# A change to a kernel

A Trainium2 kernel in Tile. Each change is traced through the code before it is run; then its result is given, and at the end why.

## The inputs

From the reference program:

~~~python
D_MODEL = 1024
BATCH = 1
SEQ = 1024
DEPTH = 1
N_META = 16
SSD_HEAD_DIM = 64
SSD_INNER = D_MODEL
SSD_HEADS = SSD_INNER // SSD_HEAD_DIM
SSD_GROUPS = 2
SSD_STATE = 128
SSD_CONV = 4
CHUNK = 128
SB_HEAD_DIM = 64
SB_WIDTH = D_MODEL
SB_HEADS = SB_WIDTH // SB_HEAD_DIM
Q_BLOCK = 128
MIX_WIDTH = SSD_INNER + SB_WIDTH
D_FF = 256 * ((8 * D_MODEL // 3 + 255) // 256)
FFN_CONV = 3
EPS = 1e-6
XBC_WIDTH = SSD_INNER + 2 * SSD_GROUPS * SSD_STATE
OFF_Z = 0
OFF_XBC = OFF_Z + SSD_INNER
OFF_DT = OFF_XBC + XBC_WIDTH
OFF_Q = OFF_DT + SSD_HEADS
OFF_K = OFF_Q + SB_WIDTH
OFF_V = OFF_K + SB_WIDTH
IN_COLS = OFF_V + SB_WIDTH
D_MIX = D_MODEL
NORM_EPS = 1e-6
GLA_HEADS = 4
GLA_DK = 64
GLA_DV = 128
GLA_KW = GLA_HEADS * GLA_DK
GLA_VW = GLA_HEADS * GLA_DV
GLA_GATE_RANK = 16
GLA_TAU = 16.0
GLA_CHUNK = 64
RWKV_HEAD = 64
RWKV_W = D_MIX - GLA_VW
RWKV_HEADS = RWKV_W // RWKV_HEAD
RWKV_DECAY_RANK = 64
RWKV_A_RANK = 64
RWKV_GN_EPS = 64e-5
GLA_IN = sum(GLA_SPLITS)
def setup_inputs(seed=0):
    out = dict(first_inputs(seed))
    for name, value in second_inputs(seed + 1).items():
        if name != "x":
            out[name + "_2"] = value
    return out
def setup_inputs(seed=0):
    import zlib
    import numpy as np
    out = dict(_drawn_inputs(seed))
    spreads = {}
    factors = {'ssd_conv_b': 5.757,
     'ffn_conv_b': 8.0,
     'gla_gate_bias_2': 5.15,
     'gla_norm_w_2': 4.399,
     'rwkv_w_up_2': 5.16,
     'rwkv_a0_2': 6.796,
     'rwkv_k_k_2': 15.944,
     'rwkv_k_a_2': 3.761,
     'rwkv_ln_w_2': 4.801,
     'rwkv_ln_b_2': 22.3}
    for name, (base, spread) in spreads.items():
        noise = np.random.default_rng([zlib.crc32(name.encode()), seed]).standard_normal(out[name].shape)
        drawn = base * np.exp(spread * noise) if base else spread * noise
        out[name] = __import__('jax').numpy.asarray(drawn.astype(out[name].dtype))
    for name, factor in factors.items():
        out[name] = (out[name] * factor).astype(out[name].dtype)
    return out
~~~

## The kernel

This version passes the check below. Parts that the changes do not touch are left out, as marked.

~~~python
from contextlib import ExitStack
import numpy as np
import concourse.bass as bass
import concourse.tile as tile
from concourse import mybir
F32 = mybir.dt.float32
F32R = mybir.dt.float32r
AF = mybir.ActivationFunctionType
ALU = mybir.AluOpType
PSUM = bass.MemoryType.PSUM
D = 1024
SEQ = 1024
META = 16
L = META + SEQ
SKIP = 14
NY = L - SKIP
KD = 8
NT = 9
TW = 114
T0 = 128
GW = 342
# ... lines 22 to 24 left out
TOFF = [0] + [T0 + TW * i for i in range(NT - 1)]
TLEN = [T0] + [TW] * (NT - 1)
PIECES = [(0, 356), (356, 342), (698, 342)]
PN = [(0, 342), (342, 342), (684, 342)]
PQ = [(0, 340), (340, 342), (682, 342)]
BLOCKS = {356: 4, 342: 3, 340: 4}
# ... lines 31 to 38 stand in the diff
def _vec(name, n):
    global NVEC
    VECS[name] = (NVEC, n)
    NVEC += n
for _n, _c in (
    ("mix_pre_g", 8), ("ssd_norm_g", 8), ("sb_norm_g", 8), ("mix_post_g", 8),
# ... lines 45 to 49 left out
    ("ln_w", 4), ("ln_b", 4), ("gla_b", 2), ("gla_g", 1),
# ... lines 51 to 70 left out
class K:
    def __init__(self, ctx, tc, io, dump=None, stop=None):
        self.ctx, self.tc, self.nc, self.io = ctx, tc, tc.nc, io
        self.dump = dump or (lambda *a: None)
# ... lines 75 to 79 left out
    def t(self, pool, shape, tag, dt=F32, bufs=None):
        kw = {} if bufs is None else {"bufs": bufs}
        return pool.tile(list(shape), dt, tag=tag, name=self.nm(tag), **kw)
    def ps(self, tag):
        g = "mm" if tag == "mm" else "x"
        return self.pp.tile([128, 512], F32, tag=g, name=self.nm(tag), bufs=2 if g == "mm" else 6)
    def vec(self, name, i):
        return self.V[:, VECS[name][0] + i : VECS[name][0] + i + 1]
    def setup(self):
        ctx, tc, nc = self.ctx, self.tc, self.nc
        self.cp = ctx.enter_context(tc.tile_pool(name="cp", bufs=1))
        self.wp = ctx.enter_context(tc.tile_pool(name="wp", bufs=2))
# ... lines 92 to 97 left out
        self.ident = self.t(c, [128, 128], "ident")
# ... lines 99 to 110 left out
    def split(self, hi, lo, src):
        self.nc.scalar.activation(hi, src, AF.Copy)
        self.nc.vector.tensor_tensor(lo, src, hi.bitcast(F32), ALU.subtract)
    def weight(self, src, m=128, kd=KD, pool=None, tag="whi", tag2="wlo", bufs=2):
        nc = self.nc
        pool = pool or self.wp
        raw = self.t(self.wp, [128, kd, m], "wraw", bufs=WRAW)
        nc.sync.dma_start(out=raw, in_=src[:, :kd, :])
        hi = self.t(pool, [128, kd, m], tag, F32R, bufs=bufs)
        lo = self.t(pool, [128, kd, m], tag2, F32R, bufs=bufs)
        self.split(hi, lo, raw)
        return hi, lo
# ... lines 123 to 125 left out
    def mm3_g(self, out, w, xh, xl, cols):
        nc = self.nc
        wh, wl = w
# ... lines 129 to 135 left out
    def piece_g(self, w, i, evac, m=128, skip=0, tag="mm"):
        hi, lo = self.a[i]
        n = hi.shape[2] - (0 if i else skip)
        ps = self.ps(tag)
# ... lines 140 to 142 left out
        for _ in self.piece_g(*a, **k):
            pass
    def project_g(self, w, evac, m=128, skip=0, fine=False):
        for i in range(3):
            g = self.piece_g(w, i, evac, m, skip)
            if fine:
                yield from g
            else:
                for _ in g:
                    pass
            yield
    @staticmethod
    def robin(*gens):
        live = list(gens)
# ... lines 157 to 165 left out
    def weave(main, fill, rate):
        due = 0.0
        for _ in main:
# ... lines 169 to 172 left out
        for _ in fill:
            pass
    def rinv_c(self, pool, accs, nt, w, width, tag="ri_s"):
        nc = self.nc
        ps = self.ps("tr")
        for i in range(nt):
            for j, acc in enumerate(accs):
                nc.tensor.matmul(
                    ps[:w, i : i + 1], acc[:, i * w : (i + 1) * w], self.ones[:, 0:1],
                    start=j == 0, stop=j == len(accs) - 1,
                )
        s = self.t(pool, [128, 16], tag)
        v = self.t(self.cp, [128, 16], "ri_v")
        a = self.t(self.cp, [128, 16], "ri_a")
        v, s, a = (x[:w, :nt] for x in (v, s, a))
        nc.vector.tensor_scalar(v, ps[:w, :nt], 1.0 / width, EPS, ALU.mult, ALU.add)
        self.rsqrt(s, v, a)
        return s
    def rinv_b(self, pool, s):
        nc = self.nc
        w, nt = s.shape
        R = self.t(pool, [128, nt * w], "ri_R")
        per = 512 // w
        for j in range(0, nt, per):
            n = min(per, nt - j)
            pr = self.ps("tr")
            for i in range(n):
                nc.tensor.matmul(
                    pr[:, i * w : (i + 1) * w], s[:, j + i : j + i + 1].to_broadcast([w, 128]),
                    self.ident[:w, :w], start=True, stop=True,
                )
            nc.scalar.activation(R[:, j * w : (j + n) * w], pr[:, : n * w], AF.Copy)
        return R
    def rinv(self, pool, accs, nt, w, width):
        return self.rinv_b(pool, self.rinv_c(self.cp, accs, nt, w, width))
    def sumsq(self, pool, acc, src, first, eng=None):
# ... lines 209 to 211 left out
        else:
            sq = self.t(pool, list(acc.shape), "sq", bufs=1)
# ... lines 214 to 217 left out
    def normalise(self, pool, i, k, src, g, R):
        nc = self.nc
        hi, lo = self.a[i]
# ... lines 221 to 223 left out
    def norm_in(self, p):
        nc = self.nc
        slots = [("yg", 2), ("yg", 2), ("sz", 2), ("sz", 2), ("xdt", 1), ("xds", 1), ("prev", 1)]
        for i, (o, n) in enumerate(PIECES):
# ... lines 228 to 236 left out
            R = self.rinv(p, accs, nb, n // nb, D)
# ... lines 238 to 241 left out
    def ssd(self):
        nc, tc = self.nc, self.tc
        with ExitStack() as st:
            p1 = st.enter_context(tc.tile_pool(name="s1", bufs=1))
            p = st.enter_context(tc.tile_pool(name="s2", bufs=1))
            ident = self.ident
# ... lines 248 to 259 left out
            def conv_tile(j, out):
# ... lines 261 to 263 left out
                def ev(i, ps):
# ... lines 265 to 273 left out
            def bc(g, Bf, C):
# ... lines 275 to 278 left out
                for cs in ((0,), (1, 2, 3, 4), (5, 6, 7, 8)):
                    pt = self.ps("tr")
                    pc = self.ps("sc")
                    n = TLEN[cs[0]]
                    lo = SKIP if cs[0] == 0 else 0
# ... lines 284 to 306 left out
            pt = self.ps("tr")
# ... lines 308 to 319 left out
            pa = self.ps("tr")
            pe = self.ps("tr")
# ... lines 322 to 337 left out
                ph = self.ps("tr")
# ... lines 339 to 368 left out
            def process(hp):
# ... lines 370 to 373 left out
                for cs in ((0,), (1, 2, 3, 4), (5, 6, 7, 8)):
                    pt = self.ps("tr")
# ... lines 376 to 390 left out
                    pst = self.ps("tr")
# ... lines 392 to 408 left out
                        pb = self.ps("sc")
# ... lines 410 to 446 left out
    def attention(self):
        nc, tc = self.nc, self.tc
        with ExitStack() as st:
            p1 = st.enter_context(tc.tile_pool(name="t1", bufs=1))
            p = st.enter_context(tc.tile_pool(name="t2", bufs=1))
            ident = self.ident
# ... lines 453 to 456 left out
            def proj(hp):
                s2 = {}
                qkv[hp] = s2
                for a, nmx in enumerate("qk"):
                    w = self.weight(self.io["w_in"][W1_QKV + 3 * hp + a])
                    hi = self.t(p, [128, L], nmx + "h", F32R)
                    lo = self.t(p, [128, L], nmx + "l", F32R, bufs=2 if nmx == "k" else 1)
                    def ev(i, ps):
                        o, n = PIECES[i]
                        self.split(hi[:, o : o + n], lo[:, o : o + n], ps)
                    yield from self.project_g(w, ev, fine=True)
                    second = lo if nmx == "q" else hi
                    for b in range(2):
                        s = self.t(p, [128, L], f"s{nmx}{b}", F32R, bufs=2)
                        for half, src in ((b, hi), (1 - b, second)):
                            nc.sync.dma_start(
                                out=s[64 * half : 64 * half + 64, :].bitcast(F32), in_=src[64 * b : 64 * b + 64, :].bitcast(F32)
                            )
                        s2[nmx, b] = s
                s2["kl"] = lo
                w = self.weight(self.io["w_in"][W1_QKV + 3 * hp + 2])
                vf = self.t(p, [128, L], "vf")
                s2["v"] = vf
                def evv(i, ps):
                    o, n = PIECES[i]
                    nc.scalar.activation(vf[:, o : o + n], ps, AF.Copy)
                yield from self.project_g(w, evv, fine=True)
            units = [(b, g, q) for g in range(3) for q in range(g, -1, -1) for b in range(2)]
            held, pvs, carry, os, v2s = {}, {}, {}, {}, {}
            def values(hp):
                vf = qkv[hp]["v"]
                v2 = v2s[0] = self.t(p, [128, NT, 2, 128], "v2", F32R)
                for cs in ((0,), (1, 2, 3, 4), (5, 6, 7, 8)):
                    pt = self.ps("tr")
# ... lines 491 to 510 left out
                ps = self.ps("sc")
# ... lines 512 to 532 left out
            def turn(hp, u, k):
# ... lines 534 to 537 left out
                pt = self.ps("tr")
# ... lines 539 to 541 left out
                wh = self.t(p, [128, GW], "wh", F32R, bufs=WB)
                wl = self.t(p, [128, GW], "wl", F32R, bufs=WB)
                cs = slice(TW * i0, GW)
                self.split(wh[:n, cs], wl[:n, cs], pt[:n, cs])
                return wh, wl, n, j, cs
            def value(hp, u, k, w):
                b, g, q = u
                wh, wl, n, j, cs = w
# ... lines 550 to 563 left out
                if b == 1:
                    cs = slice(GW * g, GW * g + GW)
# ... lines 566 to 599 left out
            def norm_piece(i, src, r, g, rest=1):
                R = self.rinv_b(p, r)
# ... lines 602 to 608 left out
            def y_ssd():
                for i in range(3):
                    yield from norm_piece(i, self.d_yg, self.r_ssd[:, 3 * i : 3 * i + 3], "ssd_norm_g", Y_REST)
                def out(m):
                    w = self.weight(self.io["w_out"][0, m])
                    def ev(i, ps):
# ... lines 615 to 641 left out
            with tc.manual_schedule(engines={mybir.EngineType.PE}):
                due = 0.0
# ... lines 644 to 650 left out
    def load_act(self, pool, src, n, tag="ld", bufs=2):
        x = self.t(pool, [128, n], tag, bufs=bufs)
        self.nc.sync.dma_start(out=x, in_=src)
        return x
    def residual(self, pool, i, x, gname, R, res, dst, skip, gnext):
# ... lines 656 to 667 left out
        R = self.rinv(pool, accs, nb, n // nb, D)
# ... lines 669 to 673 left out
    def mix(self):
        nc, tc = self.nc, self.tc
        with tc.tile_pool(name="m1", bufs=1) as p, tc.tile_pool(name="m2", bufs=1) as p2:
# ... lines 677 to 701 left out
    def ffn(self):
        nc, tc = self.nc, self.tc
        p2 = [(512 * i, 512) for i in range(2)]
        with ExitStack() as st:
# ... lines 706 to 740 left out
            for ci, ch in enumerate(chunks):
# ... lines 742 to 748 left out
                def down(i, m, w, acc=None):
                    o, n = PQ[i]
                    wh, wl = w
# ... lines 752 to 768 left out
                def last(i):
                    n = PQ[i][1]
                    accs = [self.t(p, [128, n], f"pacc{j}") for j in range(2)]
                    for m in range(8):
                        if i == 0:
                            w = self.t(p_, [128, 2, nk, 128], slots[m][0], F32R, bufs=slots[m][1])
                            raw = self.t(self.wp, [128, nk, 128], "wraw", bufs=WRAW)
# ... lines 776 to 784 left out
                for i, (o, n) in enumerate(PQ):
# ... lines 786 to 788 left out
                    rest = self.residual(
                        p, i, f[i], "ffn_post_g", self.R, lambda m, s=slice(o, o + n): self.d_h1[m][:, s],
                        lambda m, s=slice(o, o + n): self.d_h2[m][:, s], 0, "norm_w_2",
                    )
                for _ in rest:
                    pass
    def layer2(self):
        nc, tc = self.nc, self.tc
        ident = self.ident
        with ExitStack() as st:
            pc = st.enter_context(tc.tile_pool(name="l2c", bufs=1))
            wua = self.t(pc, [128, 512], "wua")
            nc.sync.dma_start(out=wua, in_=self.io["w_ua"])
            gup = self.t(pc, [16, 256], "gup")
            nc.sync.dma_start(out=gup, in_=self.io["gate_up"])
            omu = self.t(pc, [128, 13], "omu")
            mu0 = VECS["mu"][0]
            nc.vector.tensor_scalar(omu, self.V[:, mu0 : mu0 + 13], -1.0, 1.0, ALU.mult, ALU.add)
            rst = self.t(pc, [128, 8, 64], "rst")
            nc.gpsimd.memset(rst, 1.0)
            nc.gpsimd.memset(rst[:, :, 0:1], 0.0)
# ... lines 810 to 814 left out
            nc.gpsimd.tensor_copy(id2[0:64, :], ident[0:64, 0:64])
            nc.gpsimd.tensor_copy(id2[64:128, :], ident[64:128, 64:128])
            msk = self.t(pc, [128, 128], "msk")
            for r in range(2):
                rows = slice(64 * r, 64 * r + 64)
                nc.gpsimd.tensor_copy(msk[rows, 0:64], self.tri[rows, 64 * r : 64 * r + 64])
                nc.gpsimd.tensor_tensor(msk[rows, 64:128], msk[rows, 0:64], id2[rows, :], ALU.subtract)
            xt0 = self.t(pc, [128, 8, 32], "xt0")
            nc.sync.dma_start(out=xt0, in_=self.io["xt0"])
            self.l2 = dict(xt0=xt0, wua=wua, gup=gup, omu=omu, rst=rst, bo=bo, id2=id2, msk=msk)
# ... lines 825 to 859 stand in the diff
                try:
                    next(g)
                except StopIteration:
                    return
            yield
    @staticmethod
    def multi(main, *sides):
        due = [0.0] * len(sides)
        for _ in main:
            for i, (g, rate) in enumerate(sides):
                due[i] += rate
                while due[i] >= 1.0:
                    due[i] -= 1.0
                    next(g, None)
    def need(self, *tiles):
        while not self.ready.issuperset(tiles):
            next(self.fill)
    def fills(self):
        nc = self.nc
        p = self.l2p
        d_u = self.d_u
        omu = self.l2["omu"]
        def raw(ti, fn=AF.Copy, m=128):
            dst = self.d_glr if ti is None else d_u[ti]
            w = self.weight(self.io["w_glr"] if ti is None else self.io["w_in2"][ti], m)
            def ev(i, ps):
                o, n = PQ[i]
# ... lines 887 to 893 stand in the diff
            last = [self.t(p, [128, 1], f"last{i}", bufs=2) for i in range(2)]
            mu = self.vec("mu", mi)
            def ev(i, ps):
                o, n = PQ[i]
                t = self.t(p, [128, GW], "fillt", bufs=1)
                nc.scalar.activation(t[:, :n], ps, AF.Copy, scale=omu[:, mi : mi + 1])
                x = self.t(p, [128, GW], "fill", bufs=2)
                nc.vector.scalar_tensor_tensor(x[:, 1:n], ps[:, 0 : n - 1], mu, t[:, 1:n], ALU.mult, ALU.add)
                if i < 2:
                    nc.vector.tensor_copy(last[i], ps[:, n - 1 : n])
                if i == 0:
                    nc.gpsimd.tensor_copy(x[:, 0:1], t[:, 0:1])
                else:
                    nc.vector.scalar_tensor_tensor(x[:, 0:1], last[i - 1], mu, t[:, 0:1], ALU.mult, ALU.add)
# ... lines 908 to 914 stand in the diff
            for ti in (17 + pr, 19 + pr, 21 + 2 * pr, 22 + 2 * pr):
                yield from raw(ti)
            for b in range(2):
                yield from raw(25 + 2 * pr + b, AF.Silu)
        yield from mixed(0, 12)
        for pr in range(4):
# ... lines 921 to 972 stand in the diff
            yield
        R = self.rinv(p, accs, 4, 128, D)
        yield
        for m in range(8):
            d = xs[m // 4][:, m % 4, :]
            nc.vector.scalar_tensor_tensor(d, d, self.vec("final_norm_w_2", m), R, ALU.mult, ALU.mult)
            nc.sync.dma_start(out=self.io["out"][m][:, s], in_=d)
            yield
    def rw_prep(self, p, job, J):
        nc = self.nc
        pr, hf = job
        L2 = self.l2
        ident, rst, bo, id2, msk, wua = self.ident, L2["rst"], L2["bo"], L2["id2"], L2["msk"], L2["wua"]
        NU, NCH, HT = 16, 8, 512
        T = lambda shape, tag, bufs=1: self.t(p, shape, tag, bufs=bufs)
        o = HT * hf
        hs = slice(o, o + HT)
        c3 = lambda x: x.rearrange("p (c t) -> p c t", t=64)
        self.need(0, 1 + 3 * pr, 2 + 3 * pr, 3 + 3 * pr)
        wa = T([128, HT], "wa")
        nc.sync.dma_start(out=wa, in_=self.d_u[0][:, hs])
        k0 = T([128, HT], "k0", RWB)
        r0 = T([128, HT], "r0", RWB)
        PRV = T([128, NCH, 192], "PRV")
        v3 = PRV[:, :, 128:192]
        nc.sync.dma_start(out=k0, in_=self.d_u[1 + 3 * pr][:, hs])
        nc.sync.dma_start(out=r0, in_=self.d_u[2 + 3 * pr][:, hs])
        nc.sync.dma_start(out=v3, in_=c3(self.d_u[3 + 3 * pr][:, hs]))
        lw = T([128, HT], "lw")
        a = T([128, HT], "a")
        for j, (dst, bias) in enumerate(((lw, "w0"), (a, "a0"))):
            ps = self.ps("sc")
            rows = slice(64 * j, 64 * j + 64)
# ... lines 1006 to 1010 left out
        D65 = T([128, NCH, 65], "D65")
        nc.gpsimd.memset(D65[:, :, 0:1], 1.0)
        nc.scalar.activation(D65[:, :, 1:65], c3(lw), AF.Exp)
        Di = T([128, NCH, 64], "Di")
        nc.scalar.activation(Di, c3(lw), AF.Exp, scale=-1.0)
        DC = T([128, NCH, 1], "DC", 2)
        nc.gpsimd.tensor_copy(DC, D65[:, :, 64:65])
        yield
        QC = T([128, NCH, 128], "QC")
        sq = T([128, HT], "mxt", 1)
        nc.scalar.activation(sq, k0, AF.Square, scale=self.vec("k_k", pr))
        pn = self.ps("tr")
        for i in range(4):
            nc.tensor.matmul(pn[:, 2 * i : 2 * i + 2], sq[:, 128 * i : 128 * i + 128], bo[:, 0:128:64], start=True, stop=True)
# ... lines 1025 to 1028 left out
        pk = self.ps("tr")
        for i in range(4):
            for b in range(2):
                nc.tensor.matmul(
                    pk[64 * b : 64 * b + 64, 128 * i : 128 * i + 128],
                    ss[:, 2 * i + b : 2 * i + b + 1].to_broadcast([128, 64]), ident, start=True, stop=True,
                )
        kk = T([128, HT], "lw")
        nc.vector.scalar_tensor_tensor(kk, k0, self.vec("k_k", pr), pk, ALU.mult, ALU.mult)
        t = T([128, HT], "mxt", 1)
        nc.vector.tensor_scalar(t, a, 1.0, self.vec("k_a", pr), ALU.subtract, ALU.mult)
        nc.vector.scalar_tensor_tensor(k0, t, 1.0, k0, ALU.add, ALU.mult)
        nc.vector.tensor_tensor(PRV[:, :, 64:128], c3(kk), D65[:, :, 0:64], ALU.mult)
        nc.vector.tensor_tensor(PRV[:, :, 0:64], c3(r0), D65[:, :, 1:65], ALU.mult)
        yield
# ... lines 1044 to 1050 stand in the diff
        for q in range(0, NU, 4):
            ps = self.ps("sc")
            for i in range(4):
                b, c = divmod(q + i, 8)
                rows = slice(64 * b, 64 * b + 64)
                nc.tensor.matmul(ps[:, 128 * i : 128 * i + 128], QC[rows, c, :], PRV[rows, c, 0:128], start=True, stop=True)
            p3 = ps.rearrange("p (u t) -> p u t", u=4)
            nc.vector.tensor_tensor(AB[:, q : q + 4, :], p3[:, :, 64:128], msk[:, None, 64:128].to_broadcast([128, 4, 64]), ALU.mult)
            nc.vector.tensor_tensor(SB[:, q : q + 4, 64:128], p3[:, :, 0:64], msk[:, None, 0:64].to_broadcast([128, 4, 64]), ALU.mult)
            yield
        dA = self.t(self.dr, [2, 32, NU, 32], "dA", bufs=2)
        XA = T([128, 32, 32], "XA", 2)
        for k in range(2):
            rows = slice(32 * k, 32 * k + 32)
            nc.sync.dma_start(out=dA[k], in_=AB[rows, :, 32 * k : 32 * k + 32])
            for g in range(4):
                nc.sync.dma_start(out=XA[64 * k + 16 * g : 64 * k + 16 * g + 16], in_=dA[k].rearrange("i u t -> u i t"))
        hat = QC
        nc.gpsimd.tensor_tensor(hat, QC, DC.to_broadcast([128, NCH, 128]), ALU.mult)
        RG = T([128, NCH, 128], "RG", 2)
        nc.gpsimd.tensor_tensor(
            RG[:, :, 0:64], id2[:, None, :].to_broadcast([128, NCH, 64]), DC.to_broadcast([128, NCH, 64]), ALU.mult
        )
        nc.gpsimd.tensor_copy(RG[:, :, 64:128], PRV[:, :, 0:64])
        nc.vector.scalar_tensor_tensor(r0, r0, self.vec("r_k", pr), k0, ALU.mult, ALU.mult)
        pbn = self.ps("sc")
        nc.tensor.matmul(pbn, bo, r0, start=True, stop=True)
        bv = T([128, NCH, 64], "bv", 2)
        nc.vector.tensor_tensor(bv, v3, c3(pbn), ALU.mult)
        yield
        for q in range(0, NU, 8):
            pa = self.ps("tr")
            pb = self.ps("tr")
# ... lines 1084 to 1091 left out
        for q in range(0, NU, 8):
            ps = self.ps("sc")
            for i in range(8):
                nc.tensor.matmul(ps[0:64, 64 * i : 64 * i + 64], AB[64:128, q + i, :], PBV[64:128, q + i, 0:64], start=True, stop=True)
            nc.scalar.activation(PBV[0:64, q : q + 8, 64:128], ps[0:64].rearrange("p (u t) -> p u t", u=8), AF.Copy)
            yield
        J.update(SB=SB, AB=AB, PBV=PBV, XA=XA, RG=RG, bv=bv)
    def rw_solve(self, p, J):
        nc = self.nc
        L2 = self.l2
        NU = 16
        T = lambda shape, tag, bufs=1: self.t(p, shape, tag, bufs=bufs)
        AB, XA = J["AB"], J["XA"]
        XT = T([128, 8, 32], "XT")
        nc.gpsimd.tensor_copy(XT, L2["xt0"])
        for i in range(31):
            n = i // 4 + 1
            sh = [128, n, 31 - i]
            xm = T([128, 8 * 31], "XM", 1)
            m_ = xm[:, : n * (31 - i)].rearrange("p (j t) -> p j t", j=n)
            nc.vector.tensor_tensor(
                m_, XA[:, i : i + 1, i + 1 :].to_broadcast(sh), XT[:, :n, i : i + 1].to_broadcast(sh), ALU.mult
            )
            d = XT[:, :n, i + 1 :]
            nc.vector.tensor_tensor(d, d, m_, ALU.subtract)
            if i % 3 == 2:
                yield
        dT = self.t(self.dr, [2, 32, NU, 32], "dT", bufs=2)
        TT = T([64, NU, 64], "TT")
        TZ = XA[0:64, 0:NU, :]
        nc.gpsimd.memset(TT[32:64, :, 0:32], 0.0)
        for k in range(2):
# ... lines 1124 to 1130 stand in the diff
        for i in range(NU):
            nc.tensor.matmul(ps[32:64, 32 * i : 32 * i + 32], AB[0:32, i, 32:64], TZ[0:32, i, :], start=True, stop=True)
        nc.scalar.activation(TZ[32:64], ps[32:64].rearrange("p (u t) -> p u t", t=32), AF.Copy)
        yield
        ps = self.ps("sc")
        for i in range(NU):
            nc.tensor.matmul(ps[0:32, 32 * i : 32 * i + 32], TZ[32:64, i, :], TT[32:64, i, 32:64], start=True, stop=True)
        nc.scalar.activation(TT[0:32, :, 32:64], ps[0:32].rearrange("p (u t) -> p u t", t=32), AF.Copy, scale=-1.0)
        yield
        J["TT"] = TT
    def rw_chain(self, p, job, J):
        nc = self.nc
        pr, hf = job
        ident = self.ident
        NU, NCH, HT = 16, 8, 512
        T = lambda shape, tag, bufs=1: self.t(p, shape, tag, bufs=bufs)
        hs = slice(HT * hf, HT * hf + HT)
        SB, AB, PBV, TT, RG, bv = (J[n] for n in ("SB", "AB", "PBV", "TT", "RG", "bv"))
        if hf == 0:
# ... lines 1150 to 1153 left out
        self.need(13 + pr)
        sg = T([128, HT], "sg")
        nc.sync.dma_start(out=sg, in_=self.d_u[13 + pr][:, hs])
        W = AB[0:64]
        for q in range(0, NU, 8):
            ps = self.ps("sc")
# ... lines 1160 to 1165 left out
            for z in range(2):
                p3 = ps[64 * z : 64 * z + 64].rearrange("p (u t) -> p u t", u=4)
                us_ = slice(q + 4 * z, q + 4 * z + 4)
                nc.scalar.activation(W[:, us_, :], p3[:, :, 0:64], AF.Copy)
                nc.vector.tensor_scalar(PBV[0:64, us_, 0:64], p3[:, :, 64:128], -1.0, None, ALU.mult)
            yield
        for q in range(0, NCH, 4):
            ps = self.ps("sc")
# ... lines 1174 to 1178 left out
            nc.vector.tensor_tensor(RG[:, q : q + 4, :], RG[:, q : q + 4, :], p3, ALU.subtract)
            yield
        Y = T([128, 4, 128], "Y")
        for c in range(NCH):
            Mn = T([128, 64], "M", 2)
            for b in range(2):
                ps = self.ps("sc")
                rows = slice(64 * b, 64 * b + 64)
                u_ = 8 * b + c
                nc.tensor.matmul(ps[:, 0:64], SB[:, u_, :], PBV[:, u_, 0:64], start=True, stop=False)
                nc.tensor.matmul(ps[:, 0:64], RG[rows, c, :], M[rows, :], start=False, stop=True)
# ... lines 1190 to 1196 stand in the diff
        nc.vector.tensor_reduce(mean, Y2, axis=mybir.AxisListType.X, op=ALU.add)
        nc.vector.tensor_scalar(mean, mean, 1.0 / 64, None, ALU.mult)
        nc.vector.tensor_tensor(Y2, Y2, mean[:, :, None].to_broadcast([128, 8, 64]), ALU.subtract)
        ysq = T([128, 8, 64], "yf")
        nc.scalar.activation(ysq, Y2, AF.Square)
        yield
        nc.vector.tensor_reduce(vv, ysq, axis=mybir.AxisListType.X, op=ALU.add)
        nc.vector.tensor_scalar(vv, vv, 1.0 / 64, 64e-5, ALU.mult, ALU.add)
        self.rsqrt(ss, vv, aa)
        nc.vector.tensor_tensor(Y2, Y2, ss[:, :, None].to_broadcast([128, 8, 64]), ALU.mult)
        yield
        pt = self.ps("tr")
        for i in range(4):
            nc.tensor.transpose(pt[:, 128 * i : 128 * i + 128], Y[:, i, :], ident)
        yf = T([128, HT], "yf")
        nc.scalar.activation(yf, pt, AF.Identity, scale=self.vec("ln_w", pr), bias=self.vec("ln_b", pr))
        nc.vector.tensor_tensor(yf, yf, bv.rearrange("p c t -> p (c t)"), ALU.add)
        nc.vector.tensor_tensor(yf, yf, sg, ALU.mult)
        nc.sync.dma_start(out=self.d_m[4 + pr][:, hs], in_=yf)
        self.dump(f"rw{pr}_{hf}", yf)
        yield
    def rsqrt(self, s, v, a):
        nc = self.nc
        nc.scalar.activation(s, v, AF.Sqrt)
        nc.vector.reciprocal(s, s)
        nc.vector.tensor_tensor(a, s, s, ALU.mult)
# ... lines 1223 to 1291 stand in the diff
                    c = 4 * h + i
# ... lines 1293 to 1339 stand in the diff
        e = self.t(pool, shape, "sp_e")
        u = self.t(pool, shape, "sp_u")
        nc.scalar.activation(e, x, AF.Abs)
        nc.scalar.activation(e, e, AF.Exp, scale=-1.0)
        nc.vector.tensor_scalar(u, e, 1.0, None, ALU.add)
        nc.vector.scalar_tensor_tensor(e, u, 1.0, e, ALU.subtract, ALU.subtract)
        nc.scalar.activation(u, u, AF.Ln)
        nc.vector.tensor_tensor(u, u, e, ALU.subtract)
        nc.vector.scalar_tensor_tensor(out, x, 0.0, u, ALU.max, ALU.add)
    def run(self):
# ... lines 1350 to 1353 left out
        self.d_h1 = self.t(self.dr, [8, 128, SEQ], "d_h1")
        self.d_m = self.t(self.dr, [8, 128, SEQ], "d_m")
        self.d_u = self.t(self.dr, [29, 128, SEQ], "d_u")
        self.d_x = self.t(self.dr, [8, 128, SEQ], "d_x")
        self.d_glr = self.t(self.dr, [16, SEQ], "d_glr")
        self.d_h2 = self.t(self.dr, [8, 128, SEQ], "d_h2")
# ... lines 1360 to 1365 left out
def tiles_of(w, cols):
    k = w.shape[0] // 128
# ... lines 1368 to 1386 left out
    a["w_out2"] = tiles_of(i["w_out_2"][0], range(0, D, 128))
# ... lines 1388 to 1412 left out
def build(arrays, make_dump=None, stop=None):
    import concourse.bacc as bacc
    nc = bacc.Bacc("TRN2", target_bir_lowering=False, num_devices=1)
    io = {n: nc.dram_tensor("in_" + n, list(v.shape), F32, kind="ExternalInput").ap() for n, v in arrays.items()}
    io["out"] = nc.dram_tensor("out_0", [KD, 128, SEQ], F32, kind="ExternalOutput").ap()
# ... lines 1418 to 1428 left out
~~~

## The check

Each version is built for the chip and then run in the instruction-level simulator with its race detector on. The run must end, and the outputs must be finite and agree with the reference within bounds. A version can fail by a data race, a semaphore race, a deadlock, NaN or inf, wrong values, a read of memory that it has not written, or a refusal by the build. The simulator fills memory that was never written with NaN and refuses most reads of bytes that still belong to an earlier tile. Tile gives a tile its slot at its first write; tiles of one tag take their slots in the order in which the code first writes them, while other ready work may be reordered; a deadlock over slots is found when the kernel is built.

## Change 1, to the kernel above

~~~diff
--- before.py
+++ after.py
@@ -31,8 +31,7 @@
 C_XBC, C_DT, C_Q, C_K, C_V = 1024, 2560, 2576, 3600, 4624
 VECS = {}
 NVEC = 0
-GLA_RATE, RW_RATE, FILL_RATE = 0.15, 0.9, 0.2
-RW_RATE2 = 0.4
+G0_RATE, G1_RATE, G2_RATE, R_RATE, R5_RATE, S_WAIT = 3.0, 2.0, 2.0, 1.4, 1.2, 8
 WRAW, WB, KPB, BTB = 2, 3, 9, 9
 RWB = 1
 A_RATE, Y_RATE, A_LAG, A_LAG2, A6_RATE, Y_REST = 0.667, 1.5, 4, 3, 1.2, 2
@@ -825,35 +824,56 @@
             self.l2p = pc
             self.ready, self.M, self.done = set(), None, 0
             self.fill = fill = self.fills()
-            with tc.tile_pool(name="gl", bufs=1) as p:
-                for pr in range(2):
-                    self.multi(self.gla(p, pr), (fill, GLA_RATE))
-            with tc.tile_pool(name="rw", bufs=1) as p:
-                jobs = [(pr, hf) for pr in range(4) for hf in range(2)]
-                J = [{} for _ in jobs]
-                prep = [self.rw_prep(p, j, x) for j, x in zip(jobs, J)]
-                solve = [self.rw_solve(p, x) for x in J]
-                chain = [self.rw_chain(p, j, x) for j, x in zip(jobs, J)]
-                self.multi(prep[0], (fill, 0.5))
-                for n in range(9):
-                    side = prep[n + 1] if n < 7 else iter(())
-                    if n == 8:
-                        for _ in fill:
-                            pass
-                        self.finish_w(p)
-                        side = self.finish(p, 0)
-                    self.multi(
-                        chain[n - 1] if n else solve[0], (solve[n] if 0 < n < 8 else iter(()), RW_RATE2),
-                        (side, RW_RATE), (fill, FILL_RATE),
-                    )
-                    if n < 8:
-                        for _ in solve[n]:
-                            pass
-                    self.done = n
-                    for _ in side:
+            with tc.manual_schedule(engines={mybir.EngineType.PE}):
+                with tc.tile_pool(name="gl", bufs=1) as p:
+                    G = [{}, {}]
+                    gate = [self.gla_gate(p, pr, G[pr]) for pr in range(2)]
+                    main = [self.gla_main(p, pr, G[pr]) for pr in range(2)]
+                    self.need(None, 17, 19)
+                    self.merge([(gate[0], 1)], G0_RATE)
+                    self.merge([(main[0], 60), (gate[1], 12)], G1_RATE)
+                    self.merge([(main[1], 60)], G2_RATE)
+                with tc.tile_pool(name="rw", bufs=1) as p:
+                    jobs = [(pr, hf) for pr in range(4) for hf in range(2)]
+                    J = [{} for _ in jobs]
+                    prep = [self.rw_prep(p, j, x) for j, x in zip(jobs, J)] + [iter(())] * 2
+                    solve = [self.rw_solve(p, x) for x in J] + [iter(())]
+                    chain = [iter(())] + [self.rw_chain(p, j, x) for j, x in zip(jobs, J)]
+                    self.merge([(prep[0], 1)], 1.0)
+                    for n in range(9):
+                        side = self.until(prep[n + 1])
+                        if n == 8:
+                            for _ in fill:
+                                pass
+                            self.finish_w(p)
+                            side = self.finish(p, 0)
+                        rate = R_RATE if n < 5 else R5_RATE
+                        self.merge([(self.until(chain[n]), 12), (solve[n], 24), (side, 8)], rate)
+                        self.done = n
+                        self.merge([(chain[n], 8), (prep[n + 1], 12)], rate)
+                    for _ in self.finish(p, 1):
                         pass
-                for _ in self.finish(p, 1):
-                    pass
+    def merge(self, gens, rate):
+        live = [[0.0, i, g, 1.0 / n] for i, (g, n) in enumerate(gens)]
+        due = 0.0
+        while live:
+            x = min(live)
+            try:
+                next(x[2])
+            except StopIteration:
+                live.remove(x)
+                continue
+            x[0] += x[3]
+            due += rate
+            while due >= 1.0:
+                due -= 1.0
+                next(self.fill, None)
+    @staticmethod
+    def until(g):
+        for x in g:
+            if x:
+                return
+            yield
     def low(self, g, off):
         while True:
             with self.tc.high_priority(offset=-off):
@@ -887,7 +907,7 @@
                 x = self.t(p, [128, GW], "fill", bufs=2)
                 nc.scalar.activation(x[:m, :n], ps, fn)
                 nc.sync.dma_start(out=dst[:, o : o + n], in_=x[:m, :n])
-            yield from self.project_g(w, ev, m)
+            yield from self.project_g(w, ev, m, fine=True)
             self.ready.add(ti)
         def mixed(ti, mi, final=None):
             w = self.weight(self.io["w_in2"][ti])
@@ -908,7 +928,7 @@
                 if ti == 0:
                     nc.scalar.activation(x[0:64, :n], x[0:64, :n], AF.Tanh)
                 nc.sync.dma_start(out=d_u[ti][:, o : o + n], in_=x[:, :n])
-            yield from self.project_g(w, ev)
+            yield from self.project_g(w, ev, fine=True)
             self.ready.add(ti)
         yield from raw(None, m=16)
         for pr in range(2):
@@ -921,52 +941,58 @@
             for j, mi in ((0, 4 + pr), (1, pr), (2, 8 + pr)):
                 yield from mixed(1 + 3 * pr + j, mi)
             yield from raw(13 + pr, AF.Silu)
-        while self.done < 6:
+        while self.done < 4:
             yield
         for i, (o, n) in enumerate(PQ):
             hi, lo = self.act(i, n)
-            for k in range(7):
+            for k in range(6):
                 x = self.t(p, [128, GW], "fill", bufs=2)
                 nc.sync.dma_start(out=x[:, :n], in_=self.d_m[k][:, o : o + n])
                 self.split(hi[:, k, :], lo[:, k, :], x[:, :n])
                 if k % 2:
                     yield
         for m in range(8):
-            w = self.weight(self.io["w_out2"][m], kd=7)
+            w = self.weight(self.io["w_out2"][m], kd=6)
             def ev(i, ps):
                 o, n = PQ[i]
                 x = self.t(p, [128, GW], "fill", bufs=2)
                 nc.sync.dma_start(out=x[:, :n], in_=self.d_h2[m][:, o : o + n])
                 nc.vector.tensor_tensor(x[:, :n], ps, x[:, :n], ALU.add)
                 nc.sync.dma_start(out=self.d_x[m][:, o : o + n], in_=x[:, :n])
-            yield from self.project_g(w, ev)
+            yield from self.project_g(w, ev, fine=True)
     def finish_w(self, p):
         nc = self.nc
-        raw = self.t(p, [128, 8, 128], "PRV")
-        for m in range(8):
-            nc.sync.dma_start(out=raw[:, m, :], in_=self.io["w_out2"][m][:, 7, :])
-        wh = self.t(p, [128, 8, 128], "QC", F32R)
-        wl = self.t(p, [128, 8, 128], "XA", F32R, bufs=2)
-        self.split(wh, wl, raw)
-        self.w7 = wh, wl
+        self.w7 = []
+        for k, tags in enumerate((("PRV", "QC"), ("XA", "XA"))):
+            raw = self.t(self.wp, [128, 8, 128], "wraw", bufs=WRAW)
+            for m in range(8):
+                nc.sync.dma_start(out=raw[:, m, :], in_=self.io["w_out2"][m][:, 6 + k, :])
+            w = [self.t(p, [128, 8, 128], t, F32R, bufs=2 if t == "XA" else 1) for t in tags]
+            self.split(w[0], w[1], raw)
+            self.w7.append(w)
     def finish(self, p, hf):
         nc = self.nc
         s = slice(512 * hf, 512 * hf + 512)
-        wh, wl = self.w7
         xs = [self.t(p, [128, 4, 512], t, bufs=2) for t in ("SB", "PBV")]
         accs = [self.t(p, [128, 512], t, bufs=1) for t in ("a", "Di")]
         for m in range(8):
             nc.sync.dma_start(out=xs[m // 4][:, m % 4, :], in_=self.d_x[m][:, s])
-        x = self.t(p, [128, 512], "k0", bufs=RWB)
-        nc.sync.dma_start(out=x, in_=self.d_m[7][:, s])
-        hi = self.t(p, [128, 512], "r0", F32R, bufs=RWB)
-        lo = self.t(p, [128, 512], "lw", F32R)
-        self.split(hi, lo, x)
+        h = []
+        for k, (t0, t1, t2) in enumerate((("k0", "r0", "lw"), ("k0", "wa", "D65"))):
+            x = self.t(p, [128, 512], t0, bufs=RWB)
+            nc.sync.dma_start(out=x, in_=self.d_m[6 + k][:, s])
+            hi = self.t(p, [128, 512], t1, F32R, bufs=RWB)
+            lo = self.t(p, [128, 512], t2, F32R)
+            self.split(hi, lo, x)
+            h.append((hi, lo))
+            yield
         for m in range(8):
             ps = self.ps("sc")
-            nc.tensor.matmul(ps, wh[:, m, :], hi, start=True, stop=False)
-            nc.tensor.matmul(ps, wh[:, m, :], lo, start=False, stop=False)
-            nc.tensor.matmul(ps, wl[:, m, :], hi, start=False, stop=True)
+            for k in range(2):
+                (wh, wl), (hi, lo) = self.w7[k], h[k]
+                nc.tensor.matmul(ps, wh[:, m, :], hi, start=k == 0, stop=False)
+                nc.tensor.matmul(ps, wh[:, m, :], lo, start=False, stop=False)
+                nc.tensor.matmul(ps, wl[:, m, :], hi, start=False, stop=k == 1)
             d = xs[m // 4][:, m % 4, :]
             nc.vector.tensor_tensor(d, ps, d, ALU.add)
             self.sumsq2(p, accs, d, m)
@@ -1044,7 +1070,7 @@
         nc.vector.tensor_tensor(kk, kk, a, ALU.mult)
         nc.vector.tensor_tensor(QC[:, :, 0:64], c3(kk), Di, ALU.mult)
         nc.vector.tensor_tensor(QC[:, :, 64:128], c3(k0), Di, ALU.mult)
-        yield
+        yield 1
         SB = T([128, NU, 128], "SB", 2)
         AB = T([128, NU, 64], "AB", 2)
         PBV = T([128, NU, 128], "PBV", 2)
@@ -1124,7 +1150,8 @@
             rows = slice(32 * k, 32 * k + 32)
             nc.sync.dma_start(out=dT[k].rearrange("(j g) u t -> (g u) j t", g=4), in_=XT[64 * k : 64 * k + 64])
             nc.sync.dma_start(out=TT[rows, :, rows], in_=dT[k])
-        yield
+        for _ in range(S_WAIT):
+            yield
         for i in range(NU):
             nc.vector.transpose(TZ[0:32, i, :], TT[0:32, i, 0:32])
         ps = self.ps("sc")
@@ -1190,7 +1217,7 @@
                 nc.vector.tensor_copy(Mn[rows, :], ps[0:64, 0:64])
                 nc.scalar.activation(Y[64 * (c % 2) : 64 * (c % 2) + 64, c // 2, rows], ps[64:128, 0:64], AF.Copy)
             M = Mn
-            yield
+            yield c == NCH - 1
         self.M = M
         Y2 = Y.rearrange("p c (h d) -> p (c h) d", d=64)
         mean, vv, ss, aa = (T([128, 8], f"gn{i}") for i in range(4))
@@ -1223,69 +1250,75 @@
         nc.vector.tensor_tensor(a, a, v, ALU.mult)
         nc.vector.tensor_scalar(a, a, -0.5, 1.5, ALU.mult, ALU.add)
         nc.vector.tensor_tensor(s, s, a, ALU.mult)
-    def gla(self, p, pr):
+    def gla_load(self, p, ti, tag, bufs=2):
+        self.need(ti)
+        x = self.t(p, [128, SEQ], tag, bufs=bufs)
+        self.nc.sync.dma_start(out=x, in_=self.d_u[ti])
+        return x
+    def gla_gate(self, p, pr, G):
         nc = self.nc
         L2 = self.l2
-        ident, rst, gup = self.ident, L2["rst"], L2["gup"]
+        rst, gup = L2["rst"], L2["gup"]
         T = lambda shape, tag, bufs=1: self.t(p, shape, tag, bufs=bufs)
         self.need(None, 17 + pr, 19 + pr)
         glr = T([16, SEQ], "glr")
         nc.sync.dma_start(out=glr, in_=self.d_glr)
-        def proj(ti, tag, bufs=2):
-            self.need(ti)
-            return self.load_act(p, self.d_u[ti], SEQ, tag, bufs)
-        q = proj(17 + pr, "q")
-        k = proj(19 + pr, "k")
-        x = T([128, SEQ], "gx")
+        q = self.gla_load(p, 17 + pr, "q")
+        k = self.gla_load(p, 19 + pr, "k", 1)
+        x = T([128, SEQ], "gx", 2)
+        yield
         for i in range(2):
             ps = self.ps("sc")
             s = slice(512 * i, 512 * i + 512)
             nc.tensor.matmul(ps, gup[:, 128 * pr : 128 * pr + 128], glr[:, s], start=True, stop=True)
             nc.scalar.activation(x[:, s], ps, AF.Identity, bias=self.vec("gla_b", pr))
-        yield
-        e = T([128, SEQ], "ge")
+            yield
+        e = T([128, SEQ], "ge", 2)
         u = T([128, SEQ], "gu")
-        nc.scalar.activation(e, x, AF.Abs)
-        nc.scalar.activation(e, e, AF.Exp, scale=-1.0)
-        nc.vector.tensor_scalar(u, e, 1.0, None, ALU.add)
-        nc.vector.scalar_tensor_tensor(e, u, 1.0, e, ALU.subtract, ALU.subtract)
-        nc.scalar.activation(u, u, AF.Ln)
-        nc.vector.tensor_tensor(u, u, e, ALU.subtract)
-        yield
-        nc.vector.scalar_tensor_tensor(x, x, 0.0, u, ALU.min, ALU.subtract)
-        nc.vector.tensor_scalar(x, x, 1.0 / 16, None, ALU.mult)
+        eb = T([128, 16, 64], "eb", 2)
         for i in range(2):
             s = slice(512 * i, 512 * i + 512)
-            nc.vector.tensor_tensor_scan(u[:, s], rst.rearrange("p c t -> p (c t)"), x[:, s], 0.0, ALU.mult, ALU.add)
+            e_, u_, x_ = e[:, s], u[:, s], x[:, s]
+            nc.scalar.activation(e_, x_, AF.Abs)
+            nc.scalar.activation(e_, e_, AF.Exp, scale=-1.0)
+            nc.vector.tensor_scalar(u_, e_, 1.0, None, ALU.add)
+            nc.vector.scalar_tensor_tensor(e_, u_, 1.0, e_, ALU.subtract, ALU.subtract)
+            nc.scalar.activation(u_, u_, AF.Ln)
+            yield
+            nc.vector.tensor_tensor(u_, u_, e_, ALU.subtract)
+            nc.vector.scalar_tensor_tensor(x_, x_, 0.0, u_, ALU.min, ALU.subtract)
+            nc.vector.tensor_scalar(x_, x_, 1.0 / 16, None, ALU.mult)
+            nc.vector.tensor_tensor_scan(u_, rst.rearrange("p c t -> p (c t)"), x_, 0.0, ALU.mult, ALU.add)
             yield
         u3 = u.rearrange("p (c t) -> p c t", t=64)
-        eb = T([128, 16, 64], "eb")
-        nc.scalar.activation(eb, u3, AF.Exp)
-        e3 = e.rearrange("p (c t) -> p c t", t=64)
         x3 = x.rearrange("p (c t) -> p c t", t=64)
-        k3 = k.rearrange("p (c t) -> p c t", t=64)
         q3 = q.rearrange("p (c t) -> p c t", t=64)
-        nc.vector.scalar_tensor_tensor(q3, q3, 0.125, eb, ALU.mult, ALU.mult)
-        nc.scalar.activation(e, u, AF.Exp, scale=-1.0)
-        nc.vector.tensor_tensor(x3, u3[:, :, 63:64].to_broadcast([128, 16, 64]), u3, ALU.subtract)
-        nc.scalar.activation(x, x, AF.Exp)
-        yield
-        nc.vector.tensor_tensor(e, e, k, ALU.mult)
-        nc.vector.tensor_tensor(x, x, k, ALU.mult)
-        ki, ks = e, x
-        yield
+        for i in range(2):
+            s = slice(512 * i, 512 * i + 512)
+            c = slice(8 * i, 8 * i + 8)
+            nc.vector.tensor_tensor(x3[:, c], u3[:, c, 63:64].to_broadcast([128, 8, 64]), u3[:, c], ALU.subtract)
+            nc.scalar.activation(x[:, s], x[:, s], AF.Exp)
+            nc.vector.tensor_tensor(x[:, s], x[:, s], k[:, s], ALU.mult)
+            yield
+            nc.scalar.activation(eb[:, c], u3[:, c], AF.Exp)
+            nc.scalar.activation(e[:, s], u[:, s], AF.Exp, scale=-1.0)
+            yield
+            nc.vector.scalar_tensor_tensor(q3[:, c], q3[:, c], 0.125, eb[:, c], ALU.mult, ALU.mult)
+            nc.gpsimd.tensor_tensor(e[:, s], e[:, s], k[:, s], ALU.mult)
+            yield
+        G.update(q=q, ki=e, ks=x, eb=eb)
+    def gla_main(self, p, pr, G):
+        nc = self.nc
+        L2 = self.l2
+        ident = self.ident
+        T = lambda shape, tag, bufs=1: self.t(p, shape, tag, bufs=bufs)
+        q, ki, ks, eb = (G[n] for n in ("q", "ki", "ks", "eb"))
         kst = T([128, 16, 64], "kst")
         Vt = T([128, 16, 128], "vt")
         for b in range(2):
             hrow = slice(64 * b, 64 * b + 64)
-            for h in range(2):
-                pt = self.ps("tr")
-                for i in range(8):
-                    c = 8 * h + i
-                    nc.tensor.transpose(pt[0:64, 64 * i : 64 * i + 64], ks[hrow, 64 * c : 64 * c + 64], ident[hrow, hrow])
-                nc.scalar.activation(kst[hrow, 8 * h : 8 * h + 8, :], pt[0:64].rearrange("p (c t) -> p c t", c=8), AF.Copy)
-                yield
-            v = proj(21 + 2 * pr + b, "v")
+            v = self.gla_load(p, 21 + 2 * pr + b, "v")
+            yield
             for h in range(4):
                 pt = self.ps("tr")
                 for i in range(4):
@@ -1293,47 +1326,69 @@
                     nc.tensor.transpose(pt[0:64, 128 * i : 128 * i + 128], v[:, 64 * c : 64 * c + 64], ident)
                 nc.scalar.activation(Vt[hrow, 4 * h : 4 * h + 4, :], pt[0:64].rearrange("p (c t) -> p c t", c=4), AF.Copy)
                 yield
+        for h in range(2):
+            for b in range(2):
+                hrow = slice(64 * b, 64 * b + 64)
+                pt = self.ps("tr")
+                for i in range(8):
+                    c = 8 * h + i
+                    nc.tensor.transpose(pt[0:64, 64 * i : 64 * i + 64], ks[hrow, 64 * c : 64 * c + 64], ident[hrow, hrow])
+                nc.scalar.activation(kst[hrow, 8 * h : 8 * h + 8, :], pt[0:64].rearrange("p (c t) -> p c t", c=8), AF.Copy)
+                yield
         S = T([128, 16, 128], "S")
         nc.gpsimd.memset(S[:, 0, :], 0.0)
         for c in range(15):
             for b in range(2):
                 hrow = slice(64 * b, 64 * b + 64)
-                ps = self.ps("tr" if b else "sc")
+                ps = self.ps("tr")
                 nc.tensor.matmul(ps[hrow, 0:128], kst[hrow, c, :], Vt[hrow, c, :], start=True, stop=True)
                 nc.vector.scalar_tensor_tensor(
                     S[hrow, c + 1, :], S[hrow, c, :], eb[hrow, c, 63:64], ps[hrow, 0:128], ALU.mult, ALU.add
                 )
             yield
         ST = T([128, 16, 64], "ST")
-        for b in range(2):
-            hrow = slice(64 * b, 64 * b + 64)
-            o = T([128, SEQ], "go", 2)
-            for h in range(2):
-                ps = self.ps("sc")
-                for i in range(8):
-                    cs = slice(64 * (8 * h + i), 64 * (8 * h + i) + 64)
-                    nc.tensor.matmul(ps[hrow, 64 * i : 64 * i + 64], ki[hrow, cs], q[hrow, cs], start=True, stop=True)
+        o = [T([128, SEQ], "go", 2) for b in range(2)]
+        for h in range(2):
+            pss = [self.ps("sc") for b in range(2)]
+            for i in range(8):
+                cs = slice(64 * (8 * h + i), 64 * (8 * h + i) + 64)
+                for b in range(2):
+                    hrow = slice(64 * b, 64 * b + 64)
+                    nc.tensor.matmul(pss[b][hrow, 64 * i : 64 * i + 64], ki[hrow, cs], q[hrow, cs], start=True, stop=True)
+            for b in range(2):
+                hrow = slice(64 * b, 64 * b + 64)
                 nc.vector.tensor_tensor(
-                    ST[hrow, 8 * h : 8 * h + 8, :], ps[hrow].rearrange("p (c t) -> p c t", t=64),
+                    ST[hrow, 8 * h : 8 * h + 8, :], pss[b][hrow].rearrange("p (c t) -> p c t", t=64),
                     L2["msk"][hrow, None, 0:64].to_broadcast([64, 8, 64]), ALU.mult,
                 )
+            yield
+        for h in range(2):
+            for b in range(2):
+                hrow = slice(64 * b, 64 * b + 64)
                 po = self.ps("pv")
                 for i in range(8):
                     c = 8 * h + i
                     d = po[:, 64 * i : 64 * i + 64]
                     nc.tensor.matmul(d, Vt[hrow, c, :], ST[hrow, c, :], start=True, stop=False)
                     nc.tensor.matmul(d, S[hrow, c, :], q[hrow, 64 * c : 64 * c + 64], start=False, stop=True)
-                nc.scalar.activation(o[:, 512 * h : 512 * h + 512], po, AF.Copy)
+                    if i % 4 == 3:
+                        yield
+                nc.scalar.activation(o[b][:, 512 * h : 512 * h + 512], po, AF.Copy)
+        for b in range(2):
+            sq = T([128, SEQ], "gsq")
+            nc.scalar.activation(sq, o[b], AF.Square)
+            for _ in range(3):
                 yield
-            sq = T([128, SEQ], "gsq")
-            nc.scalar.activation(sq, o, AF.Square)
-            R = self.rinv(p, [sq], 8, 128, 128)
-            yield
-            g = proj(25 + 2 * pr + b, "gg")
-            nc.vector.scalar_tensor_tensor(o, o, self.vec("gla_g", 0), R, ALU.mult, ALU.mult)
-            nc.vector.tensor_tensor(o, o, g, ALU.mult)
-            nc.sync.dma_start(out=self.d_m[2 * pr + b], in_=o)
-            self.dump(f"gla{2*pr+b}", o)
+            r = self.rinv_c(self.cp, [sq], 8, 128, 128)
+            for _ in range(3):
+                yield
+            R = self.rinv_b(p, r)
+            yield
+            g = self.gla_load(p, 25 + 2 * pr + b, "gg", 1)
+            nc.vector.scalar_tensor_tensor(o[b], o[b], self.vec("gla_g", 0), R, ALU.mult, ALU.mult)
+            nc.vector.tensor_tensor(o[b], o[b], g, ALU.mult)
+            nc.sync.dma_start(out=self.d_m[2 * pr + b], in_=o[b])
+            self.dump(f"gla{2*pr+b}", o[b])
             yield
     def softplus(self, pool, out, x, shape):
         nc = self.nc
~~~

### Trace

**Step 1. Hunks, in order.**
- Constants: the three old rates become `G0_RATE..R5_RATE, S_WAIT`.
- `layer2`: PE goes under `manual_schedule`. `merge` and `until` replace `multi`, and `done = n` moves between two merges.
- `raw`, `mixed`: `fine=True`, so the fill is cut into smaller steps.
- `fills` tail: gate `done < 4`, six planes `d_m[0..5]`, `kd=6`.
- `finish_w`, `finish`: two planes, 6 and 7; tags `wraw`, `PRV`, `QC`, `XA` twice, `k0` twice, `r0`, `wa`, `lw`, `D65`.
- `rw_prep`, `rw_chain`: flagged yields. `rw_solve`: eight yields.
- `gla` becomes `gla_gate` and `gla_main`, with tags `gx`, `ge`, `eb` at 2 and `k`, `gg` at 1.

**Step 2. Names and generators.** `prep` has 8 + 2 entries and is read to index 9. `chain` has 1 + 8 and `solve` 8 + 1, both read to index 8. `min(live)` compares `[float, i, ...]`; `i` is unique, so generators are never compared. In `until`, `return` leaves the inner generator alive because the list holds it, so the second merge resumes it. `need` calls `next(self.fill)`, and `fills` calls neither `need` nor `merge`, so it is never re-entered. Every tile named in `need` is produced before `while self.done < 4`, so no `need` spins there.

**Step 3. Jobs across one n.** At n, the first merge runs `chain[n]` (job n-1) to its flag, all of `solve[n]`, and `prep[n+1]` to its flag. `SB`, `AB`, `PBV` have two slots; job n+1 first writes them after its flag, in the second merge. By then job n-1 has issued its last `SB`, `PBV` and `RG` matmuls, at c = 7. PE's fixed order therefore never puts a slot's new writer ahead of the old reader. `TT` has one slot: `solve[n]` clears it after 10 yields (10/24 = 0.42), while the `chain[n]` loops that start from `TT` lie at the first steps of 1/12 (0 to 0.17). The matmuls in lines 1160-1165 are left out.

`bv` has two slots, and job n+1's is the third. The reader of job n-1's is in the chain tail, third step, at 2/8 = 0.25; the new write is in the fifth prep step, at 4/12 = 0.33. The reader is earlier in code. `self.M = M` runs on the first resume, before `chain[n+1]` starts.

**Step 4. `finish`.** `finish_w` runs at n = 8. `solve[7]` ended at n = 7, so both `XA` slots are free; 8x128 and 32x32 floats are both 4096 bytes. `PRV` and `QC` belonged to `prep[7]`, which has ended. `finish(p, 0)` takes job 6's `SB` and `PBV` slots while `chain[8]` uses job 7's. It reads columns 0:512 of `d_m[6]` (job 4) and `d_m[7]` (job 6), finished at n = 5 and 7. `finish(p, 1)` follows the whole of `chain[8]`. The second `k0` tile waits only for the first split. Sums run `start=k == 0` to `stop=k == 1`, six matmuls in one bank, so the opening one clears the bits and the rest add, as the Trainium skill's PSUM page states.

**Step 5. GLA.** `gate[1]` runs beside `main[0]`: `q`, `gx`, `ge`, `eb` have two slots, while `k`, `gu`, `glr` have one each, last read by `gate[0]`, which is finished. `main[1]` starts after `main[0]`, so single `kst`, `vt`, `S`, `ST` are safe. The new `nc.gpsimd.tensor_tensor(e, e, k)` is all SBUF, so GpSimd's lack of a PSUM port is not touched. In the score loop `pss[0]` and `pss[1]` are separate tiles, hence separate banks, and each matmul is complete by itself; the two row tiles never meet in one bank. In the scan, `u_` is one half and `rst` is 512 wide, as before. `kst`, `Vt` and `ST` are fully written for both halves before the `S` and `po` loops read them. `ri_s` in `cp` has one slot; `rinv_b` reads it before the next `rinv_c`. Slots grow by three 4 KiB tiles and shrink by two; the total cannot be formed.

**Step 6. The gate `done < 4`.** Does the fill read `d_m[5]` before job 3 writes it? `d_m[4 + pr][:, hs]` for pr = 1, hf = 1 is written in the tail of `chain[4]`, third resume. `self.done = 4` is set before that tail. Fill piece 1 reads `d_m[5][:, 340:682]`, which covers columns from 512. After the gate, that read is in the sixth `next`: three for piece 0, three for piece 1.

In the second merge at n = 4 the order is chain, prep, prep, chain, prep, chain. Fills after the first five: 1, 1, 2, 1, then 1 as the float sum falls just short of 2.0: six. If the fill already stands at the gate, the sixth reads unwritten columns one step before the write. Code order does not exclude this, so the fill's position decides.

**Step 7. Where the fill stands.** `mm3_g`'s yields are left out; one per k plane would give 8 + 1 a piece, 27 a tile, 30 tiles, 810 before the gate. Under that assumption:
- `gate[1]`'s `need` forces nine tiles, about 244.
- The rest of that merge, 55 + 13 steps at rate 2, brings about 378.
- `main[1]` adds 110: 488. `prep[0]` adds 12: 500. n = 0 adds 30 + 12: 542.
- `prep[2]` needs tile 6, the 21st: forced to 568.
- n = 1, 2, 3 add about 46 + 16 each: about 752.
- The first merge of n = 4 adds 46: about 798.

So about 12 remain before the gate when `done` becomes 4, and six more come before the tail's DMA is emitted. The fill then stands still in the last projection, and `d_m[5]` is written first. Hidden yields in `rw_prep` would eat the margin, at about 1.4 per prep each; coarser yields in `mm3_g` would remove it, finer ones would widen it.

**Step 8. Fill tail.** `kd=6` makes planes 0..5 of `hi`, `lo` the ones read, and `for k in range(6)` writes these same six. At n = 8 the fill is exhausted with `done` = 7, so `d_x` is complete in code before `finish` reads it.

**Step 9. Weighing.** The slot orders close and operands are legal. The riskiest new access is the fill's read of `d_m[5][:, 340:682]` against the `chain[4]` tail. What closes it is the fill's count rather than a guard: with the likely yields it is about a dozen steps short of the gate. If that count is wrong, the first failure is an unwritten DRAM read, met as NaN or a refused read. The forecast is a pass, with that doubt kept.

Verdict before the run: it passes the check (chance of passing: 69 in 100).

### Result

The version produced NaN or inf.

~~~text
NonfiniteError: d_m_9_84 has 21760 nan elements, 49.707602339181285%
~~~

## Trying a fix

Step 6 found this fault. The message's 21760 NaNs are 128 rows by 170 columns, 512 to 681 of `d_m[5][:, 340:682]`; 49.7% gives a 342-column read. Step 7's count was wrong. `self.done = n` must follow the `chain[n]` tail's write.

~~~diff
--- before.py
+++ after.py
@@ -850,6 +850,6 @@
                         rate = R_RATE if n < 5 else R5_RATE
                         self.merge([(self.until(chain[n]), 12), (solve[n], 24), (side, 8)], rate)
+                        self.merge([(chain[n], 8), (prep[n + 1], 12)], rate)
                         self.done = n
-                        self.merge([(chain[n], 8), (prep[n + 1], 12)], rate)
                     for _ in self.finish(p, 1):
                         pass
~~~

With `done` at 4 only after the second merge, `chain[4]` has emitted its write of `d_m[5]` before the fill passes its gate, wherever the fill stands. At n = 8 the drain sees 7, so it ends. No tile or tag is added. The delayed fill moves projection matmuls in PE's fixed order, and the first NaN may have hidden a later fault in `finish` or a slot order; both seem unlikely. Chance of passing: 88 in 100.

The patched version passed the check.

The pass confirms that the store order was the fault met, and no second fault showed; the patched version was not run on a chip. The patch cures: the gate opens only after `chain[4]` is exhausted. It gives up the fill's chance to load the tail planes during the second merge of n = 4. "Step 7's count was wrong" agrees with the failure, but which left-out yield misled it stays unknown.

## Why change 1 failed

The deciding rule is in the code: `done` must mean that the chain's writes are in program order. Tile orders by that order, so no wait can save a reader emitted too early. Before the change, `multi` ran `chain[n - 1]` to its end ahead of `self.done = n`. A chip would be harmed too: it would mix whatever HBM held into the output (not run).

The trace in hindsight. Step 6 had the fault, and its six fills recount correctly. Step 1 miscounts the constants: the diff removes four old rates, `RW_RATE2` among them, not three; this has no part in the failure.

Step 7 then talked it away. It put the fill at about 798 of 810 steps, though the yields of `mm3_g` and parts of the generators are left out. A margin of a dozen on guessed counts closes nothing, and the failure shows that the fill had reached the gate.

Step 9's "What closes it is the fill's count rather than a guard" assumed that a tuned rate may stand in for an ordering. The printed `while self.done < 4` is the only guard, and it was released before the write that it should cover.

The slot and `finish` checks of steps 3 to 5 are not contradicted by the runs.

To carry over. When a change splits a producer generator in two, check that the progress flag is set after the part that emits the store. A rate that usually keeps the consumer behind is not an ordering.
